# A change to a kernel

A Trainium2 kernel in raw Bass. Each change is traced through the code before it is run; then its result is given, and at the end why.

## The inputs

From the reference program:

~~~python
D_MODEL = 1024
BATCH = 1
SEQ = 1024
DEPTH = 2
CHUNK = 64
BRANCH_WIDTH = D_MODEL // 2
N_BRANCHES = 4
HEAD_DIM = 64
N_Q_HEADS = BRANCH_WIDTH // HEAD_DIM
N_KV_HEADS = 2
Q_PER_KV = N_Q_HEADS // N_KV_HEADS
KV_WIDTH = N_KV_HEADS * HEAD_DIM
WINDOW = 128
WINDOW_CHUNKS = WINDOW // CHUNK
ROPE_THETA = 10000.0
POOL_WINDOWS = (2, 4, 8, 16)
N_POOL_GROUPS = len(POOL_WINDOWS)
POOL_GROUP = BRANCH_WIDTH // N_POOL_GROUPS
SGU_CHUNK = 128
N_SGU_GROUPS = 4
SGU_GROUP = BRANCH_WIDTH // N_SGU_GROUPS
CONV_WIDTH = 31
EPS = 1e-6
_SIZES = (
    BRANCH_WIDTH, KV_WIDTH, KV_WIDTH, BRANCH_WIDTH,
    BRANCH_WIDTH, BRANCH_WIDTH,
    BRANCH_WIDTH, BRANCH_WIDTH, BRANCH_WIDTH,
    BRANCH_WIDTH, BRANCH_WIDTH, BRANCH_WIDTH,
    N_BRANCHES * D_MODEL,
)
IN_WIDTH = int(sum(_SIZES))
SPLIT_POINTS = tuple(int(v) for v in np.cumsum(_SIZES)[:-1])
kernel_name = "hybrid_parallel_gated_streaming_block"
_drawn_inputs = setup_inputs
def setup_inputs(seed: int = 0) -> dict:
    key = jax.random.key(seed)
    ks = jax.random.split(key, 20)
    f32 = jnp.float32
    nrm = lambda k, shape, s: jax.random.normal(k, shape, f32) * s
    L, W = DEPTH, BRANCH_WIDTH
    return {
        "x": nrm(ks[0], (BATCH, SEQ, D_MODEL), 1.0),
        "norm_g": 1.0 + nrm(ks[1], (L, D_MODEL), 0.05),
        "w_in": nrm(ks[2], (L, D_MODEL, IN_WIDTH), D_MODEL ** -0.5),
        "q_norm_g": 1.0 + nrm(ks[3], (L, HEAD_DIM), 0.05),
        "k_norm_g": 1.0 + nrm(ks[4], (L, HEAD_DIM), 0.05),
        "attn_sinks": nrm(ks[5], (L, N_Q_HEADS), 0.5),
        "pool_mix": nrm(ks[6], (L, N_POOL_GROUPS, POOL_GROUP, POOL_GROUP), POOL_GROUP ** -0.5),
        "pool_scale": 1.0 + nrm(ks[7], (L, W), 0.1),
        "sgu_ln_g": 1.0 + nrm(ks[8], (L, W), 0.05),
        "sgu_ln_b": nrm(ks[9], (L, W), 0.02),
        "sgu_w": nrm(ks[10], (L, N_SGU_GROUPS, SGU_CHUNK, SGU_CHUNK), SGU_CHUNK ** -0.5),
        "sgu_b": 1.0 + nrm(ks[11], (L, N_SGU_GROUPS, SGU_CHUNK), 0.1),
        "conv_w": nrm(ks[12], (L, CONV_WIDTH, W), CONV_WIDTH ** -0.5),
        "conv_b": nrm(ks[13], (L, W), 0.02),
        "conv_ln_g": 1.0 + nrm(ks[14], (L, W), 0.05),
        "conv_ln_b": nrm(ks[15], (L, W), 0.02),
        "w_branch": nrm(ks[16], (L, N_BRANCHES, W, D_MODEL), W ** -0.5),
        "w_out": nrm(ks[17], (L, D_MODEL, D_MODEL), D_MODEL ** -0.5),
    }
def setup_inputs(seed=0):
    import zlib
    import numpy as np
    out = dict(_drawn_inputs(seed))
    spreads = {}
    factors = {'q_norm_g': 8.0,
     'k_norm_g': 8.0,
     'attn_sinks': 8.0,
     'sgu_ln_g': 3.358,
     'sgu_ln_b': 7.84,
     'conv_b': 5.627,
     'conv_ln_g': 3.896,
     'conv_ln_b': 8.0}
    for name, (base, spread) in spreads.items():
        noise = np.random.default_rng([zlib.crc32(name.encode()), seed]).standard_normal(out[name].shape)
        drawn = base * np.exp(spread * noise) if base else spread * noise
        out[name] = __import__('jax').numpy.asarray(drawn.astype(out[name].dtype))
    for name, factor in factors.items():
        out[name] = (out[name] * factor).astype(out[name].dtype)
    return out
~~~

## The kernel

This version passes the check below. Parts that the changes do not touch are left out, as marked.

~~~python
from contextlib import ExitStack
import concourse.bass as bass
from concourse import mybir
from concourse.alu_op_type import AluOpType as ALU
F32 = mybir.dt.float32
F32R = mybir.dt.float32r
ACT = mybir.ActivationFunctionType
AX = mybir.AxisListType
P = 128
LAYERS = 2
D = 1024
SEQ = 1024
W = 512
HD = 64
CHUNK = 64
NCHUNK = SEQ // CHUNK
KT = D // P
WT = W // P
TT = SEQ // P
HALF = 512
TAPS = 31
PADC = TAPS + 1
SW = PADC + SEQ
# ... lines 24 to 29 left out
UK = 4
# ... lines 31 to 65 left out
def schedule():
# ... lines 67 to 75 left out
    for name, n in STAGES:
        merge = name in MERGES
        for i in range(n):
# ... lines 79 to 100 left out
            if merge:
                last[form[name, i, "bA"]] = step[name, i, "B12"]
                last[form[name, i, "bB"]] = max(step[name, i, "B21"], step[name, i, "B22"])
# ... lines 104 to 113 left out
def hybrid_block(nc, x, wstream, cols, rows, sgu_wt, pool_mix, rope, ident_in, edge_in, x_rows, out):
    ctx = ExitStack()
    with ctx:
        cursor = [(nc.sbuf_base + 31) // 32 * 32]
        def place(name, shape, dt, at=None):
            n = 4
            for v in shape[1:]:
                n *= v
            if at is None:
                at = cursor[0]
                cursor[0] = at + (n + 31) // 32 * 32
                assert cursor[0] <= nc.sbuf_usable_end, (name, cursor[0], nc.sbuf_usable_end)
            return nc.alloc_sbuf_tensor_at(name, shape, dt, offset=at)
        def sem(name):
            return ctx.enter_context(nc.semaphore(name))
# ... lines 129 to 134 left out
        OPERAND = {"p1": S_B11, "p6": S_F6, "p5": S_F5, "p2": S_B21, "p7": S_F7, "p3": S_B22, "p4": S_F4}
        at_b = cursor[0]
        bhi = place("bhi", [P, WT, SEQ], F32R)
        at_oc = cursor[0]
        blo = place("blo", [P, WT, SEQ], F32R)
        oc = place("oc", [P, WT, SEQ], F32, at_oc)
# ... lines 141 to 147 left out
        pt2 = place("pt2", [P, PW], F32, at_b + 8064)
        pt3 = place("pt3", [P, PW], F32, at_b + 12224)
        raw = place("raw", [P, RAWS, UW], F32)
        wsum = place("wsum", [P, 2, UW], F32)
# ... lines 152 to 157 stand in the diff
        v1 = place("v1", [P, HALF], F32)
        y1 = place("y1", [P, HALF], F32)
        at_m = cursor[0]
        s1 = place("s1", [P, HALF], F32)
        pmix = [place("pmix0", [P, 2, P], F32, at_t), place("pmix1", [P, 2, P], F32, at_m)]
        at_p = cursor[0]
        prev = place("prev", [P, 4, HALF], F32)
        at_s = cursor[0]
# ... lines 166 to 168 left out
        sgt = place("sgt", [P, WT, P], F32, at_z + 16384)
# ... lines 170 to 172 left out
        spreads = place("spreads", [P, SEQ], F32, at_z + 12288)
        sumsq = place("sumsq", [P, SEQ], F32, at_z)
# ... lines 175 to 177 left out
        vt = place("vt", [P, TT, P], F32, at_s)
# ... lines 179 to 181 left out
        kt = place("kt", [P, SEQ], F32, at_z)
# ... lines 183 to 187 left out
        vst = place("vst", [P, 2, P], F32, at_s + 4096)
        pt1 = place("pt1", [P, PW], F32, at_p)
        pt = [pt0, pt1, pt2, pt3]
        pool1 = place("pool1", [P, PW], F32, at_p + 4160)
        pool2 = place("pool2", [P, PW], F32, at_p + 8320)
# ... lines 193 to 198 stand in the diff
        stq = place("stq", [P, 2, 96], F32, at_s + 4096)
        stv = place("stv", [P, TT, 2, 6], F32, at_t + 8192)
        mv = place("mv", [P, TT, 2], F32)
        rstd = place("rstd", [P, 2, TT], F32)
        allp = place("allp", [P, LAYERS, C_N], F32)
        rms = place("rms", [P, TT], F32)
# ... lines 205 to 211 stand in the diff
        BANK_AP = dict(a=acc[:, 0, 0:HALF], b=acc[:, 0, HALF:SEQ], c=acc[:, 1, 0:HALF], d=acc[:, 1, HALF:SEQ])
        qd = nc.dram_tensor("qd", (TT, P, W), F32).ap()
        rd = nc.dram_tensor("rd", (LAYERS, TT, P), F32).ap()
# ... lines 215 to 288 left out
        p_turned = sem("p_turned")
        pt_ready = sem("pt_ready")
        pv_done = sem("pv_done")
        o_ready = sem("o_ready")
# ... lines 293 to 298 stand in the diff
        d_sumsq = sem("d_sumsq")
        d_var = sem("d_var")
        d_root = sem("d_root")
        d_normed = sem("d_normed")
# ... lines 303 to 322 left out
        def tile_bank(t):
            return (acc, aux)[t // 4][:, t % 4 // 2, t % 2 * HALF:(t % 2 + 1) * HALF]
        def kv_banks(c):
            return aux[:, c, :].rearrange("p (t c) -> p t c", c=2 * P)
# ... lines 327 to 331 left out
        def bank_n(L, bank, key, k=0):
# ... lines 333 to 341 left out
        def adds_before(L, st):
            return L * 8 + {"MC": 0, "MA": 0, "MB": 4, "MD": 8}[st]
# ... lines 344 to 375 left out
        def load_rows(queue, L):
            queue.dma_start(rowb[:], rows[L:L + 1, :].partition_broadcast(P)).then_inc(rows_loaded, 16)
            queue.dma_start(sgt[:], sgu_wt[L]).then_inc(rows_loaded, 16)
# ... lines 379 to 381 left out
        def _(sp):
# ... lines 383 to 392 left out
            def store_blocks(L, st, i):
                for n, q in enumerate(BLOCKS):
                    bank = BANK_OF[q]
                    sp.wait_ge(taken[bank], bank_n(L, bank, (st, i), {"B11": 2, "B12": 3, "B22": 3, "B21": 3}[q]))
# ... lines 397 to 428 left out
            for L in range(LAYERS):
# ... lines 430 to 503 left out
                sp.wait_ge(step_done, stepped(L, "MD", 3, "B22"))
# ... lines 505 to 516 left out
        def _(pool):
# ... lines 518 to 531 left out
            def add(out, a, b, done):
                nc.gpsimd.tensor_tensor(out, a, b, ALU.add).then_inc(done, 1)
            def add_block(L, st, i, q):
                n = BLOCKS.index(q)
                bank = BANK_OF[q]
                pool.wait_ge(taken[bank], bank_n(L, bank, (st, i), {"B11": 2, "B12": 3, "B22": 3, "B21": 3}[q]))
# ... lines 538 to 543 left out
            for L in range(LAYERS):
# ... lines 545 to 548 left out
                for st, n in STAGES:
                    for i in range(n):
# ... lines 551 to 556 left out
                        pool.wait_ge(lo_made, split(L, st, i, "p1") - 1)
# ... lines 558 to 572 left out
                        pool.wait_ge(lo_made, split(L, st, i, "p5"))
# ... lines 574 to 584 left out
        def _(pe):
            def three(dst, hi, lo, slot, kt0, first, last, cols=slice(0, HALF), resumed=False):
                for k in range(UK):
                    wh = whi[:, slot, k * P:(k + 1) * P]
                    wl = wlo[:, slot, k * P:(k + 1) * P]
                    for n, (w, m) in enumerate(((wh, hi), (wh, lo), (wl, hi))):
                        mm = nc.tensor.matmul(dst, w, m[:, kt0 + k, cols], start=first and k == 0 and n == 0,
                                              stop=last and k == UK - 1 and n == 2, skip_group_check=resumed)
                return mm
            def pair(L, st, i, between=None):
                between = between or {}
                for q in PROD + (blocks(st, i) if st in MERGES else ()):
# ... lines 597 to 601 left out
                    if (st, i) == ("U", 0) and q in ("p6", "p5", "p7", "p4"):
                        pe.wait_ge(form_ready, L * 8 + {"p5": 2, "p7": 4, "p6": 6, "p4": 8}[q])
                    if (st, i) == ("O", 1) and q in ("p6", "p5", "p7", "p4"):
                        pe.wait_ge(mix_ready, mix_n(L, {"p6": "F6", "p5": "F5", "p7": "F7", "p4": "F4"}[q], 3))
                    pe.wait_ge(lo_made, split(L, st, i, name))
                    pe.wait_ge(taken[bank], bank_n(L, bank, (st, i), TAKEN_BEFORE[q]))
                    if q in PROD:
                        s = OPERAND[q]
                        mm = three(BANK_AP[bank], fhi[s], flo[s], slot, 0, q not in ("p2", "p4"), True,
                                   resumed=q in ("p2", "p4"))
                    else:
# ... lines 613 to 615 left out
                        mm = three(BANK_AP[bank], bhi, blo, slot, 0, True, True, slice(t * HALF, (t + 1) * HALF))
                    mm.then_inc(step_done, 1)
            def token_major(L, name, n, between=None):
                per = KT // n
                width = W // per
                for k in range(n):
# ... lines 622 to 630 left out
                    for n_tile, (kx, tile) in enumerate(work):
# ... lines 632 to 643 left out
                        if name == "KV":
                            dst = aux[:, tile // 4, tile % 4 * width:(tile % 4 + 1) * width]
# ... lines 646 to 648 left out
                        for e in range(per):
                            kk = kx * per + e
                            s = (X_SLOT if name == "VS" else H_SLOT)[kk // UK, tile // 4]
                            at = slice(tile % 4 * P, (tile % 4 + 1) * P)
                            w_at = slice(e * width, (e + 1) * width)
                            for m, (h, w) in enumerate(((fhi, whi), (flo, whi), (fhi, wlo))):
                                mm = nc.tensor.matmul(dst, h[s][:, kk % UK, at], w[:, slot, w_at],
                                                      start=kk == 0 and m == 0 and (name != "KV" or tile % 2 == 0),
                                                      stop=kk == KT - 1 and m == 2, skip_group_check=name == "KV")
                        if n_tile == 3 and k == n - 1 and name != "KV":
                            mm.then_inc(half_done, 1)
                        if tile == 3:
                            mm.then_inc(step_done, 1)
                    if between and k in between:
                        between[k]()
            def token_sums(L):
                pe.wait_ge(taken["d"], L * BANK_N["d"])
                pe.wait_ge(xsq_added, 2 * (KT - 1))
                for n in range(TT):
                    mm = nc.tensor.matmul(acc[:, 1, HALF + n:HALF + n + 1], sumsq[:, n * P:(n + 1) * P],
                                          ones[:, 0:1], start=True, stop=True)
                mm.then_inc(tok_summed, 1)
            def row_sums(L):
                pe.wait_ge(bias_made, 2 * L + 1)
                pe.wait_ge(q_taken, 4 * L + 4)
                nc.tensor.matmul(acc[:, 1, 0:HALF], ones[:], sgt[:].rearrange("p g i -> p (g i)"),
                                 start=True, stop=True).then_inc(row_summed, 1)
            def sgu_mix(L, groups):
                pe.wait_ge(vs_ready, 2 * TT * (L + 1))
                if groups[0] == 0:
                    pe.wait_ge(q_taken, 4 * L + 4)
                    pe.wait_ge(bias_made, 2 * L + 2)
                else:
                    pe.wait_ge(kv_taken, 4 * L + 4)
                for g in groups:
                    dst = (acc, aux)[g // 2][:, g % 2, :]
                    for n in range(TT):
                        mm = nc.tensor.matmul(dst[:, n * P:(n + 1) * P], vs[g // 2][:, g % 2, n, :],
                                              sgt[:, g, :], start=True, stop=True)
                    mm.then_inc(sgu_mixed, 1)
            def turn_q(L, n):
# ... lines 690 to 694 left out
                for e, t in enumerate(tiles):
                    for j in range(WT):
                        mm = nc.tensor.transpose(aux[:, n % 2, e * HALF + j * P:e * HALF + (j + 1) * P],
                                                 rotq[:, t, j * P:(j + 1) * P], ident[:])
                mm.then_inc(turned, 1)
            def turn_k(L):
                pe.wait_ge(turn_taken, 9 * L + 6)
                pe.wait_ge(roped, 6 * L + 6)
                for t in range(TT):
                    mm = nc.tensor.transpose(aux[:, 0, t * P:(t + 1) * P], krot[t // 4][:, t % 4, :], ident[:])
                mm.then_inc(turned, 1)
            def scores(L, m):
# ... lines 707 to 712 left out
                for e in range(2):
                    for jp in range(2):
                        n = 2 * e + jp
                        for g in range(2):
                            rows_g = slice(g * HD, (g + 1) * HD)
                            keys = ks[rows_g, :] if e == 0 else kt[rows_g, m * P:(m + 1) * P]
                            mm = nc.tensor.matmul(aux[:, 0, g * HALF + n * P:g * HALF + (n + 1) * P],
                                                  qs[rows_g, m % 2, e, 2 * jp:2 * jp + 2, :],
                                                  keys, start=True, stop=True)
                mm.then_inc(scored, 1)
            def turn_probs(L, m):
# ... lines 724 to 726 left out
                for n in range(8):
                    mm = nc.tensor.transpose(aux[:, 1, n * P:(n + 1) * P], prob[:, n, :], ident[:])
                mm.then_inc(p_turned, 1)
            def weigh_values(L, m):
                pe.wait_ge(pt_ready, L * TT + m + 1)
                for e in range(2):
                    for g in range(2):
                        n = 4 * g + 2 * e
                        v = vst[:, m % 2, g * HD:(g + 1) * HD] if e == 0 else vt[:, m, g * HD:(g + 1) * HD]
                        mm = nc.tensor.matmul(aux[g * HD:(g + 1) * HD, 1, e * 4 * CHUNK:(e + 1) * 4 * CHUNK], v,
                                              probt[:, n:n + 2, :], start=True, stop=True)
                mm.then_inc(pv_done, 1)
            def fold(L, i, names):
                pe.wait_ge(mix_loaded[i], 16 * (L + 1))
                for q in names:
# ... lines 742 to 746 left out
                    at = (n - 1) % 2 * HALF
                    for k in range(UK):
                        mm = nc.tensor.matmul(aux[:, 0, at + k * P:at + (k + 1) * P],
# ... lines 750 to 768 stand in the diff
                    pe.wait_ge(lo_made, split(L, "O", 0, q))
                    slot = (L * FORMS + FORM["O", 0, q]) % SLOTS
                    for t in range(2):
                        operand = ("B11", "B12") if half == 0 else ("B21", "B22")
                        if tile == 0:
                            pe.wait_ge(mix_ready, mix_n(L, operand[t], 3))
                        bank = FIRST_BANK[tile, t]
                        if half == 0:
                            pe.wait_ge(taken[bank], bank_n(L, bank, ("O", 0)))
                        s = MIX_SLOT[operand[t]]
                        three(BANK_AP[bank], fhi[s], flo[s], slot, 0, half == 0, half == 1).then_inc(step_done, 1)
            pe.wait_ge(consts_made, 1)
            for _ in range(WARMUP):
                nc.tensor.matmul(acc[:, 1, 0:P], ones[:], ones[:], start=True, stop=True)
            for L in range(LAYERS):
                token_major(L, "VS", 8)
                token_major(L, "Q", 8)
                token_major(L, "KV", 4, {0: lambda L=L: row_sums(L), 2: lambda L=L: sgu_mix(L, (0, 1))})
                pe.wait_ge(sgu_taken, 4 * L + 2)
                pair(L, "U", 0, {"p7": lambda L=L: sgu_mix(L, (2, 3))})
                pair(L, "U", 1, {"p2": lambda L=L: (pe.wait_ge(ident_loaded, 16), turn_q(L, 0)),
                                  "p4": lambda L=L: turn_q(L, 1)})
                pair(L, "ZC", 0, {"p6": lambda L=L: turn_q(L, 2), "p2": lambda L=L: turn_q(L, 3)})
                pair(L, "ZC", 1, {"p1": lambda L=L: turn_k(L)})
                for i in range(4):
# ... lines 794 to 800 left out
                    pair(L, "MC", i, {"p1": before_first,
                                      "p2": lambda L=L, i=i: turn_probs(L, 2 * i),
                                      "p4": before_last,
                                      "B22": lambda L=L, i=i: turn_probs(L, 2 * i + 1)})
                for i in range(4):
                    pair(L, "GLU", i, {"p1": lambda L=L: weigh_values(L, 7)} if i == 0 else None)
# ... lines 807 to 811 left out
                                  "B11": lambda L=L: fold(L, 0, ("w22", "w12"))})
                pair(L, "P", 0, {"p7": lambda L=L: fold(L, 1, ("w11", "w21")),
                                 "p2": lambda L=L: fold(L, 1, ("w22", "w12"))})
                pair(L, "P", 1)
# ... lines 816 to 822 stand in the diff
                for i in range(4):
                    pair(L, "MD", i)
                first_out(L)
                for i in range(1, 4):
                    pair(L, "O", i)
        @block.scalar
        def _(act):
            def copy(dst, src):
                return nc.scalar.activation(dst, src, ACT.Copy)
            def high(f):
# ... lines 833 to 840 left out
                if name in ("p6", "p5", "p7", "p3"):
                    act.wait_ge(sums_made, sum_n(L, key[0], key[1], {"p5": 1, "p6": 2, "p7": 3, "p3": 4}[name]))
# ... lines 843 to 846 left out
                else:
                    unit = {"p1": "w11", "p2": "w12", "p4": "w22"}.get(name, name)
# ... lines 849 to 854 left out
                copy(whi[:, f % SLOTS, :], src).then_inc(hi_made, 1)
# ... lines 856 to 868 left out
            def rms_stage(L):
# ... lines 870 to 873 left out
                nc.scalar.activation(rms[:], acc[:, 1, HALF:HALF + TT] if L else rms[:], ACT.Sqrt, bias=epst[:],
# ... lines 875 to 889 left out
            def h_rounded(L, k):
                act.wait_ge(step_done, stepped(L, "VS", k))
                for t in range(2):
                    act.wait_ge(h_scaled, (L * KT + k) * 2 + t + 1)
                    copy(fhi[H_SLOT[k // UK, t]][:, k % UK, :], x_block(k, t)).then_inc(h_hi, 1)
# ... lines 895 to 899 left out
            def form_rounded(L, n):
# ... lines 901 to 903 left out
                copy(fhi[slot][:, at, :], src[:, at, :]).then_inc(form_hi, 1)
            def begin_pair(L, st, i, after=None):
                act.wait_ge(step_done, stepped(L, st, i, "p1"))
                copy(xs[:, i % 2, :], BANK_AP["a"]).then_inc(taken["a"], 1)
# ... lines 908 to 917 left out
            def squash_first(L, st, i, func):
                act.wait_ge(step_done, stepped(L, st, i, "p2"))
# ... lines 920 to 925 left out
            def branch_rounded(L, st, i, q, src):
# ... lines 927 to 929 left out
                else:
                    act.wait_ge(gate_mul, (L * 4 + GATES.index(st)) * 6 + 3 * i + ("C22", "C12", "C21").index(q) + 1)
# ... lines 932 to 934 left out
                copy(bhi[:, j, at], product).then_inc(b_hi, 1)
            def take_folded(L, i, names):
                for q in names:
# ... lines 938 to 941 left out
                    copy(raw[:, u % RAWS, :], aux[:, 0, at:at + HALF]).then_inc(folded, 1)
# ... lines 943 to 958 left out
            def merge_pair(L, st, i, after=None):
                after = after or {}
                begin_pair(L, st, i, after)
                squash(L, st, i, "C22", ACT.Sigmoid)
                next_high(L, st, i, "p7")
                if "p7" in after:
                    after["p7"]()
                squash_first(L, st, i, ACT.Sigmoid)
                next_high(L, st, i, "p2")
                if "p2" in after:
                    after["p2"]()
                squash(L, st, i, "C12", ACT.Sigmoid)
                if "p3" in after:
                    after["p3"]()
                next_high(L, st, i, "p3")
                if "c21" in after:
                    after["c21"]()
                squash(L, st, i, "C21", ACT.Sigmoid)
                if "C21" in after:
                    after["C21"]()
                next_high(L, st, i, "p4")
                if "p4" in after:
                    after["p4"]()
                next_high(L, st, i, "bA")
                if "bA" in after:
                    after["bA"]()
                next_high(L, st, i, "bB")
# ... lines 986 to 1000 left out
            def square_k(L, t):
                nc.scalar.activation(krot[t][:], kv_banks(t)[:, :, 0:P], ACT.Square).then_inc(squared, 1)
                copy(vt[:, 4 * t:4 * t + 4, :], kv_banks(t)[:, :, P:2 * P]).then_inc(kv_taken, 1)
# ... lines 1004 to 1025 left out
            def take_turned_k(L):
                act.wait_ge(turned, 5 * L + 5)
                copy(kt[:], aux[:, 0, :]).then_inc(turn_taken, 1)
            def stage_keys(L, m):
# ... lines 1030 to 1039 left out
                copy(vst[CHUNK:P, m % 2, :], vt[CHUNK:P, (m - 1) % TT, :]).then_inc(staged, 1)
# ... lines 1041 to 1049 left out
            def mix_rounded(L, q, ds):
# ... lines 1051 to 1054 left out
                for e in ds:
# ... lines 1056 to 1062 left out
                    copy(fhi[MIX_SLOT[q]][:, e, :], mix_part(q, e)).then_inc(mix_hi, 1)
# ... lines 1064 to 1084 left out
            for L in range(LAYERS):
# ... lines 1086 to 1157 left out
                def plain_pair(st, i, first=None, after=None):
                    begin_pair(L, st, i, after)
                    for q in ("p7", "p2", "p3", "p4"):
                        if q == "p2" and first:
                            act.wait_ge(step_done, stepped(L, st, i, "p2"))
# ... lines 1163 to 1167 left out
                plain_pair("U", 1, None, {"p2": lambda L=L: take_turned_q(L, 0), "p4": lambda L=L: take_turned_q(L, 1)})
                gate_pair(L, "ZC", 0, branch_c, {"p6": lambda L=L: take_turned_q(L, 2),
                                                 "p2": lambda L=L: take_turned_q(L, 3)})
                gate_pair(L, "ZC", 1, branch_c, {"p1": lambda L=L: take_turned_k(L),
                                                 "p6": lambda L=L: stage_keys(L, 0)})
                for i in range(4):
                    merge_pair(L, "MC", i, {"p1": lambda L=L, i=i: exps(L, 2 * i),
                                            "c21": lambda L=L, i=i: exps(L, 2 * i + 1)})
                for i in range(4):
# ... lines 1177 to 1179 left out
                    next_high(L, "GLU", i, "p2")
# ... lines 1181 to 1185 left out
                for i in range(3):
                    merge_pair(L, "MA", i)
                merge_pair(L, "MA", 3, {"p3": lambda L=L: take_folded(L, 0, ("w11", "w21")),
                                        "C21": lambda L=L: take_folded(L, 0, ("w22", "w12"))})
                for i in range(2):
                    def first(i=i):
                        copy(pt[tile_of("P", i, 0)][:, POOL_PAD:POOL_PAD + HALF], BANK_AP["a"]).then_inc(taken["a"], 1)
                    plain_pair("P", i, first, None if i else {
                        "p5": lambda L=L: take_folded(L, 1, ("w11", "w21")),
# ... lines 1195 to 1197 left out
                def squares(js):
                    for j in js:
                        act.wait_ge(d_centred, L * WT + j + 1)
                        if j >= 2:
# ... lines 1202 to 1207 stand in the diff
                                         scale=1.0 / W).then_inc(d_root, 1)
                def swish(js):
                    for j in js:
                        act.wait_ge(d_normed, L * WT + j + 1)
                        nc.scalar.activation(conv[:, j, PADC:SW], conv[:, j, PADC:SW], ACT.Silu,
# ... lines 1213 to 1220 stand in the diff
                for i in range(3):
                    merge_pair(L, "MD", i)
                def mixes(*groups):
                    for q, ds in groups:
                        mix_rounded(L, q, ds)
                merge_pair(L, "MD", 3, {"p1": lambda: mixes(("B11", range(4))),
                                        "p7": lambda: mixes(("F5", range(4))),
                                        "p2": lambda: mixes(("B21", (0, 1))),
                                        "p3": lambda: mixes(("B22", (0, 1))),
                                        "C21": lambda: mixes(("B12", range(4))),
                                        "bA": lambda: mixes(("B21", (2, 3)), ("B22", (2,)))})
# ... lines 1232 to 1246 left out
                mixes(("B22", (3,)))
# ... lines 1248 to 1262 left out
                for i in range(1, 4):
                    begin_pair(L, "O", i, {"p1": lambda: square_x(0, 1), "p6": lambda: mixes(("F4", range(4))),
                                           "p5": lambda: square_x(2, 3)} if i == 1 else
                               {"p6": lambda i=i: next_rounded(i, "p6", (0, 1)),
                                "p5": lambda i=i: next_rounded(i, "p6", (2, 3))})
                    next_high(L, "O", i, "p7")
                    new_x(4 * i)
                    next_high(L, "O", i, "p2")
# ... lines 1271 to 1281 left out
        def _(dve):
# ... lines 1283 to 1286 left out
            def sub(out, a, b):
                return nc.vector.tensor_tensor(out, a, b, ALU.subtract)
            def scaled(out, a, s, b, op):
                return nc.vector.scalar_tensor_tensor(out=out, in0=a, scalar=s, in1=b, op0=ALU.mult, op1=op)
            def square_added(n):
# ... lines 1292 to 1296 left out
                dve.drain()
# ... lines 1298 to 1309 left out
            def h_rest(L, k, t):
                dve.wait_ge(h_hi, (L * KT + k) * 2 + t + 1)
                s = H_SLOT[k // UK, t]
                sub(flo[s][:, k % UK, :], x_block(k, t), fhi[s][:, k % UK, :].bitcast(F32)).then_inc(h_ready, 1)
# ... lines 1314 to 1333 left out
            def form_rest(L, n):
# ... lines 1335 to 1337 left out
                sub(flo[slot][:, at, :], src[:, at, :], fhi[slot][:, at, :].bitcast(F32)).then_inc(form_ready, 1)
# ... lines 1339 to 1344 left out
            def mean_squares(L, n):
                t0, nt, nh = CHUNKS[n]
                _, _, squares = rope_view(n)
# ... lines 1348 to 1351 left out
            def normalise(L, n):
# ... lines 1353 to 1358 left out
                dve.drain()
# ... lines 1360 to 1363 left out
            def rotate_steps(L, n):
# ... lines 1365 to 1372 left out
                def first():
                    dve.drain()
# ... lines 1375 to 1379 left out
                def third():
                    dve.drain()
# ... lines 1382 to 1398 left out
            def sum_v(L, st, i):
                dve.wait_ge(step_done, stepped(L, st, i, "p5"))
                dve.drain()
                add(v1[:], xs[:, i % 2, :], BANK_AP["c"]).then_inc(taken["c"], 1)
            def sum_22(L, st, i, dst):
                dve.wait_ge(step_done, stepped(L, st, i, "p7"))
                dve.drain()
                scaled(dst, v1[:], -1.0, BANK_AP["d"], ALU.subtract).then_inc(taken["d"], 1)
            def sum_12(L, st, i, dst):
                dve.wait_ge(step_done, stepped(L, st, i, "p3"))
                dve.drain()
                return add(dst, v1[:], BANK_AP["c"])
            def sum_21(L, st, i, dst):
                dve.wait_ge(step_done, stepped(L, st, i, "p4"))
                dve.drain()
                return scaled(dst, xs[:, i % 2, :], -1.0, BANK_AP["d"], ALU.subtract)
            convf = conv[:].rearrange("p s t -> p (s t)")
            def taps(L, n0, n1):
                for n in range(n0, min(n1, WT * TAPS)):
# ... lines 1418 to 1421 left out
                    dve.drain()
# ... lines 1423 to 1427 left out
            def gate(L, st, i, q, src):
                r, t = {"C11": (0, 0), "C22": (1, 1), "C12": (0, 1), "C21": (1, 0)}[q]
                dve.wait_ge(squashed, squash_n(L, st, i, ("C22", "C11", "C12", "C21").index(q) + 1))
# ... lines 1431 to 1433 left out
                dst, done = (s, taken["a"]) if q == "C11" else (z, gate_mul)
                if st == "ZB":
                    scaled(dst, s, allp[:, L, C_PS + j:C_PS + j + 1], z, ALU.mult).then_inc(done, 1)
                else:
                    mul(dst, z, s).then_inc(done, 1)
            def gate_rest(L, st, i, q, src):
# ... lines 1440 to 1444 left out
                dve.drain()
                if q == "C11":
                    sub(blo[:, j, at], src(j)[:, at], bhi[:, j, at].bitcast(F32)).then_inc(gated, 1)
                else:
                    bank = {"C22": "b", "C12": "c", "C21": "d"}[q]
                    sub(blo[:, j, at], BANK_AP[bank], bhi[:, j, at].bitcast(F32)).then_inc(taken[bank], 1)
# ... lines 1451 to 1484 left out
            def merge_block(L, st, i, q):
# ... lines 1486 to 1497 left out
                else:
                    dve.wait_ge(squashed, squash_n(L, st, i, {"B22": 1, "B12": 2, "B21": 3}[q]))
# ... lines 1500 to 1502 left out
                else:
# ... lines 1504 to 1510 left out
                    dve.drain()
                    add(merged_block(d, t), merged_block(d, t), BANK_AP[bank]).then_inc(taken[bank], 1)
            def merge_sums(L, st, i, between):
# ... lines 1514 to 1522 left out
                for n, q in enumerate(blocks(st, i)):
                    between[4 + n]()
                    merge_block(L, st, i, q)
            def nothing():
                return None
            def row_max(L, m):
                dve.wait_ge(scored, L * TT + m + 1)
                sc = aux[:, 0, :].rearrange("p (n k) -> p n k", k=P)
                if m == 0:
# ... lines 1532 to 1534 left out
                    dve.drain()
                nc.vector.tensor_reduce(st[:, MAXS, :], sc, AX.X, ALU.max)
                dve.drain()
                scaled(st[:, NMAX, :], st[:, MAXS, :], -SCALE, nsink[:], ALU.min)
                dve.drain()
                sub(st[:, SDIFF, :], st[:, NMAX, :], nsink[:]).then_inc(rowmax, 1)
            def prob_norm(L, m):
                dve.wait_ge(probs_ready, L * TT + m + 1)
                add(st[:, DEN, :], st[:, PSUM_, :], st[:, ESINK, :])
                dve.drain()
                nc.vector.reciprocal(st[:, RDEN, :], st[:, DEN, :])
                dve.drain()
                mul(prob[:], prob[:], st[:, RDEN, :].unsqueeze(2).to_broadcast([P, 8, P])).then_inc(normed, 1)
            def take_probs(L, m):
                dve.wait_ge(p_turned, L * TT + m + 1)
                nc.vector.tensor_copy(probt[:].rearrange("p n q -> p (n q)"), aux[:, 1, :]).then_inc(pt_ready, 1)
            def take_o(L, m):
# ... lines 1552 to 1554 left out
                nc.vector.tensor_copy(ost[:, m % 2, :, :].rearrange("p n (e q) -> p e n q", e=2),
                                      aux[:, 1, 0:8 * CHUNK].rearrange("p (e n q) -> p e n q", e=2, n=4)
                                      ).then_inc(o_ready, 1)
            def pool_steps(L, j):
                w = POOL_W[j]
                levels = [pt[j]] + [(pool1, pool2)[e % 2] for e in range(w.bit_length() - 1)]
                def doubled(e):
                    src, dst, shift = levels[e], levels[e + 1], 1 << e
                    dve.drain()
                    add(dst[:, POOL_PAD:], src[:, POOL_PAD:], src[:, POOL_PAD - shift:POOL_PAD - shift + SEQ])
                def finished():
                    total = levels[-1]
                    dve.drain()
                    mul(ptmp[:], total[:, POOL_PAD:2 * POOL_PAD], edge[:, j, :])
                    scaled(oc[:, j, :], total[:, POOL_PAD:], 1.0 / w, pt[j][:, POOL_PAD:], ALU.subtract)
                    dve.drain()
                    sub(oc[:, j, 0:POOL_PAD], ptmp[:], pt[j][:, POOL_PAD:2 * POOL_PAD])
                return [lambda e=e: doubled(e) for e in range(len(levels) - 1)] + [finished]
            def branch_c(j):
                return oc[:, j, :]
            def branch_d(j):
# ... lines 1576 to 1581 stand in the diff
                if k == 4:
                    norms(0)
                for t in (1, 0):
                    x_rest(0, k, t)
            cv = [conv[:, j, PADC:SW] for j in range(WT + 1)]
            for L in range(LAYERS):
# ... lines 1588 to 1590 left out
                def row_bias():
                    dve.wait_ge(row_summed, L + 1)
                    for g in range(WT):
                        bias = rowb[:, R_BS + g * P:R_BS + (g + 1) * P]
                        op = scaled(bias, acc[:, 1, g * P:(g + 1) * P],
# ... lines 1596 to 1599 left out
                nc.vector.memset(sgt[CHUNK:P, :, 0:CHUNK], 0.0).then_inc(bias_made, 1)
# ... lines 1601 to 1605 left out
                dve.drain()
# ... lines 1607 to 1609 left out
                for _ in range(2):
                    dve.drain()
# ... lines 1612 to 1617 left out
                dve.drain()
                mul(rstd[:, 1, :], rstd[:, 1, :], rms[:])
                dve.drain()
# ... lines 1621 to 1629 left out
                for n in range(4, 8):
                    form(L, n)
                    form_rest(L, n - 4)
                    dve.drain()
# ... lines 1634 to 1655 left out
                def last_mixes():
                    dve.drain()
                    mix_taken(L, 2)
                    mix_taken(L, 3)
                for i in range(2):
# ... lines 1661 to 1669 left out
                    dve.drain()
                    mul(b_[:, HALF:SEQ], b_[:, HALF:SEQ], BANK_AP["b"]).then_inc(taken["b"], 1)
                    turns[2]()
                    dve.wait_ge(step_done, stepped(L, "U", i, "p2"))
                    mul(a_[:, 0:HALF], a_[:, 0:HALF], BANK_AP["a"]).then_inc(taken["a"], 1)
                    sum_12(L, "U", i, BANK_AP["c"])
                    dve.drain()
                    mul(a_[:, HALF:SEQ], a_[:, HALF:SEQ], BANK_AP["c"]).then_inc(taken["c"], 1)
                    sum_21(L, "U", i, BANK_AP["d"])
                    dve.drain()
# ... lines 1680 to 1685 left out
                dve.drain()
# ... lines 1687 to 1710 left out
                for i in range(4):
# ... lines 1712 to 1727 left out
                    mul(hid[:, HALF:SEQ], y1[:], BANK_AP["c"]).then_inc(taken["c"], 1)
                    sum_21(L, "GLU", i, BANK_AP["d"]).then_inc(taken["d"], 1)
                    dve.wait_ge(taken["a"], bank_n(L, "a", ("GLU", i), 2))
                    dve.drain()
# ... lines 1732 to 1756 left out
                for n in range(4):
                    dve.wait_ge(m_added[n], 16 * adds_before(L, "MB"))
# ... lines 1759 to 1782 left out
                dve.drain()
                gate_pair(L, "ZB", 1, branch_c, at, CONV_ZB)
                at += CONV_ZB
                merge_sums(L, "MB", 0, tap_slots(at, WT * TAPS - at))
                def centre(j):
                    scaled(cv[j], aux[:, 0, :], -1.0 / W, cv[j], ALU.add).then_inc(d_centred, 1)
                def conv_sum(a, b, done=None):
                    dve.drain()
# ... lines 1791 to 1802 stand in the diff
                    centre(1)
                def rest_there():
                    centre(2)
# ... lines 1806 to 1812 stand in the diff
                    nc.vector.reciprocal(cv[WT][:, at], cv[WT][:, at])
                def normal(js):
                    dve.drain()
                    for j in js:
                        mul(cv[j], cv[j], cv[WT]).then_inc(d_normed, 1)
                merge_sums(L, "MB", 3, (nothing, lambda: invert(0), lambda: invert(1), lambda: invert(2),
                                        lambda: invert(3), lambda: normal((0, 1)), lambda: normal((2, 3)), nothing))
# ... lines 1820 to 1822 left out
                def mix_rest(q, ds):
                    for e in ds:
                        dve.wait_ge(mix_hi, L * MIX_COUNT + MIX_HI.index((q, e)) + 1)
                        dve.drain()
                        s = MIX_SLOT[q]
                        sub(flo[s][:, e, :], mix_part(q, e), fhi[s][:, e, :].bitcast(F32)
                            ).then_inc(mix_ready, 1)
                def mix_form(q, ds):
                    for e in ds:
                        dve.drain()
                        dst = mix_part(q, e)
                        if q == "F5":
                            op = sub(dst, merged_block(e, 0), merged_block(e, 1))
                        elif q == "F7":
                            op = sub(dst, merged_block(e + 4, 1), dst)
# ... lines 1838 to 1842 left out
                for i in range(3):
                    merge_sums(L, "MD", i, (nothing,) * 8)
                all4, low2, high2 = range(4), (0, 1), (2, 3)
                mix_rest("B11", low2)
                merge_sums(L, "MD", 3, (lambda: mix_rest("B11", high2), lambda: mix_form("F5", low2),
                                        lambda: (mix_form("F5", high2), mix_rest("F5", low2)),
                                        lambda: mix_rest("B21", low2), lambda: mix_rest("B22", low2),
                                        lambda: mix_rest("B12", low2), lambda: mix_rest("B12", high2),
                                        lambda: mix_rest("F5", high2)))
                mix_rest("B21", high2)
                mix_rest("B22", high2)
# ... lines 1854 to 1878 left out
                for i in range(1, 4):
# ... lines 1880 to 1891 left out
                    dve.drain()
# ... lines 1893 to 1896 left out
                    dve.wait_ge(step_done, stepped(L, "O", i, "p2"))
# ... lines 1898 to 1901 left out
                    dve.drain()
# ... lines 1903 to 1907 left out
                    dve.drain()
                    sub(x_block(2 * i + 1, 0), x_block(2 * i + 1, 0), BANK_AP["d"]).then_inc(taken["d"], 1)
# ... lines 1910 to 1918 left out
    at = dict(zip(names, [sum(sizes[:i]) for i in range(len(sizes))]))
# ... lines 1920 to 1925 left out
    at, merge0 = column_tiles()
# ... lines 1927 to 2011 left out
~~~

## The check

Each version is built for the chip and then run in the instruction-level simulator with its race detector on. The run must end, and the outputs must be finite and agree with the reference within bounds. A version can fail by a data race, a semaphore race, a deadlock, NaN or inf, wrong values, a read of memory that it has not written, or a refusal by the build. The simulator fills memory that was never written with NaN and refuses most reads of bytes that still belong to an earlier tile.

## Change 1, to the kernel above

~~~diff
--- before.py
+++ after.py
@@ -152,6 +152,7 @@
         whi = place("whi", [P, SLOTS, UW], F32R)
         wlo = place("wlo", [P, SLOTS, UW], F32R)
         at_z = cursor[0]
+        at_conv = cursor[0]
         conv = place("conv", [P, WT + 1, SW], F32)
         at_t = cursor[0]
         xs = place("xs", [P, 2, HALF], F32)
@@ -193,6 +194,8 @@
         edge = place("edge", [P, WT, POOL_PAD], F32, at_p + 12480)
         ptmp = place("ptmp", [P, POOL_PAD], F32, at_p + 12736)
         csq = place("csq", [P, SEQ], F32, at_s)
+        csum_hi = place("csum_hi", [P, SEQ], F32R, at_s)
+        csum_lo = place("csum_lo", [P, SEQ], F32R, at_conv + 4 * (WT * SW + PADC))
         mx = [place(f"mx{d}", [P, SEQ], F32, at_z + 4096 * d) for d in range(5)]
         mx.append(place("mx5", [P, SEQ], F32, at_s))
         st = place("st", [P, 8, 8], F32)
@@ -205,7 +208,9 @@
         shift = place("shift", [P, TT], F32)
         nsink = place("nsink", [P, 8], F32)
         epst = place("epst", [P, 1], F32)
+        at_ones = cursor[0]
         ones = place("ones", [P, P], F32)
+        ones_r = place("ones_r", [P, P], F32R, at_ones)
         ident = place("ident", [P, P], F32)
         acc = ctx.enter_context(nc.psum_tensor("acc", [P, 2, SEQ], F32))
         aux = ctx.enter_context(nc.psum_tensor("aux", [P, 2, SEQ], F32))
@@ -293,6 +298,8 @@
         fold_done = sem("fold_done")
         folded = sem("folded")
         conv_summed = sem("conv_summed")
+        csum_high = sem("csum_high")
+        csum_low = sem("csum_low")
         d_mean = sem("d_mean")
         d_centred = sem("d_centred")
         d_squared = sem("d_squared")
@@ -750,19 +757,20 @@
                                               raw[:, u % RAWS, k * P:(k + 1) * P],
                                               pmix[i][:, int(q in ("w21", "w22")), :], start=True, stop=True)
                     mm.then_inc(fold_done, 1)
-            def ones_sum(src, p, done):
+            def conv_ones(done):
                 for t in range(2):
-                    mm = nc.tensor.matmul(aux[:, p, t * HALF:(t + 1) * HALF], ones[:],
-                                          src[:, t * HALF:(t + 1) * HALF], start=True, stop=True)
+                    at = slice(t * HALF, (t + 1) * HALF)
+                    nc.tensor.matmul(aux[:, 0, at], ones_r[:], csum_hi[:, at], start=True, stop=False)
+                    mm = nc.tensor.matmul(aux[:, 0, at], ones_r[:], csum_lo[:, at], start=False, stop=True)
                 mm.then_inc(done, 1)
             def conv_mean(L):
-                pe.wait_ge(conv_summed, L + 1)
+                pe.wait_ge(csum_low, 2 * L + 1)
                 pe.wait_ge(folded, 8 * (L + 1))
-                ones_sum(conv[:, WT, PADC:SW], 0, d_mean)
+                conv_ones(d_mean)
             def conv_var(L):
                 pe.wait_ge(d_centred, WT * (L + 1))
-                pe.wait_ge(d_sumsq, 3 * L + 3)
-                ones_sum(conv[:, WT, PADC:SW], 0, d_var)
+                pe.wait_ge(csum_low, 2 * L + 2)
+                conv_ones(d_var)
             def first_out(L):
                 for q in FIRST_OUT:
                     half, tile = {"w11": (0, 0), "w21": (0, 1), "w12": (1, 0), "w22": (1, 1)}[q]
@@ -816,7 +824,7 @@
                 for i in range(2):
                     pair(L, "ZB", i)
                 for i in range(4):
-                    between = {1: {"B12": lambda L=L: conv_mean(L)}, 2: {"B12": lambda L=L: conv_var(L)}}
+                    between = {1: {"B12": lambda L=L: conv_mean(L)}, 2: {"B22": lambda L=L: conv_var(L)}}
                     pair(L, "MB", i, between.get(i))
                 for i in range(2):
                     pair(L, "ZD", i)
@@ -1202,6 +1210,12 @@
                             act.wait_ge(d_sumsq, L * 3 + j - 1)
                         dst = conv[:, WT, PADC:SW] if j == 0 else csq[:]
                         nc.scalar.activation(dst, conv[:, j, PADC:SW], ACT.Square).then_inc(d_squared, 1)
+                def sum_high(n):
+                    if n == 0:
+                        act.wait_ge(conv_summed, L + 1)
+                    else:
+                        act.wait_ge(d_sumsq, 3 * L + 3)
+                    copy(csum_hi[:], conv[:, WT, PADC:SW]).then_inc(csum_high, 1)
                 def normal_root():
                     act.wait_ge(d_var, L + 1)
                     nc.scalar.activation(conv[:, WT, PADC:SW], aux[:, 0, :], ACT.Sqrt, bias=epst[:],
@@ -1213,8 +1227,9 @@
                                              bias=allp[:, L, C_CLB + j:C_CLB + j + 1],
                                              scale=allp[:, L, C_CLG + j:C_CLG + j + 1]).then_inc(d_act, 1)
                 merge_pair(L, "MB", 0)
-                merge_pair(L, "MB", 1)
-                merge_pair(L, "MB", 2, {"p1": lambda: squares((0, 1)), "p5": lambda: squares((2, 3))})
+                merge_pair(L, "MB", 1, {"p2": lambda: sum_high(0)})
+                merge_pair(L, "MB", 2, {"p1": lambda: squares((0, 1)), "p5": lambda: squares((2, 3)),
+                                        "C21": lambda: sum_high(1)})
                 merge_pair(L, "MB", 3, {"p1": normal_root, "bA": lambda: swish(range(4))})
                 for i in range(2):
                     gate_pair(L, "ZD", i, branch_d)
@@ -1576,6 +1591,8 @@
                 return conv[:, j, PADC:SW]
             nc.vector.memset(ones[:], 1.0)
             nc.vector.memset(epst[:], EPS)
+            dve.drain()
+            nc.vector.tensor_copy(ones_r[:], ones[:])
             nc.vector.memset(st[:], 0.0).then_inc(consts_made, 1)
             dve.wait_ge(cols_loaded, 16)
             for k in range(KT):
@@ -1791,12 +1808,16 @@
                     op = add(cv[WT], a, b)
                     if done is not None:
                         op.then_inc(done, 1)
+                def sum_low(n):
+                    dve.wait_ge(csum_high, 2 * L + n + 1)
+                    sub(csum_lo[:], cv[WT], csum_hi[:].bitcast(F32)).then_inc(csum_low, 1)
                 def add_square(j):
                     dve.wait_ge(d_squared, L * WT + j + 1)
                     dve.drain()
                     add(cv[WT], cv[WT], csq[:]).then_inc(d_sumsq, 1)
                 merge_sums(L, "MB", 1, (lambda: conv_sum(cv[0], cv[1]), lambda: conv_sum(cv[WT], cv[2]),
-                                        lambda: conv_sum(cv[WT], cv[3], conv_summed)) + (nothing,) * 5)
+                                        lambda: conv_sum(cv[WT], cv[3], conv_summed), lambda: sum_low(0))
+                           + (nothing,) * 4)
                 def mean_there():
                     dve.wait_ge(d_mean, L + 1)
                     centre(0)
@@ -1806,7 +1827,7 @@
                     centre(3)
                 mean_there()
                 merge_sums(L, "MB", 2, (rest_there, lambda: add_square(1), lambda: add_square(2),
-                                        lambda: add_square(3)) + (nothing,) * 4)
+                                        lambda: add_square(3), nothing, lambda: sum_low(1)) + (nothing,) * 2)
                 def invert(e):
                     dve.wait_ge(d_root, L + 1)
                     at = slice(e * 256, (e + 1) * 256)
~~~

### Trace

1. The hunks, in order.
 - `at_conv` names the start of `conv`, and no byte moves.
 - `csum_hi` is F32R `[P, SEQ]` at `at_s`. `csum_lo` is F32R `[P, SEQ]` at `at_conv + 4 * (WT * SW + PADC)`.
 - `ones_r` is an F32R tensor at `at_ones`.
 - Two semaphores are added: `csum_high` and `csum_low`.
 - PE: `ones_sum` becomes `conv_ones`, with two F32R matmuls per bank of `aux[:, 0, :]`. The waits in `conv_mean` and `conv_var` change.
 - PE: `conv_var` moves from MB 2 "B12" to "B22".
 - ScalarE: `sum_high` is added at MB 1 "p2" and MB 2 "C21".
 - VectorE: a drain and a copy into `ones_r` are added. `sum_low(0)` goes into slot 3 of MB 1, and `sum_low(1)` into slot 5 of MB 2.

2. Addresses. `SW` = 32 + 1024 = 1056 and `WT` = 4, so `csum_lo` starts at `at_conv` + 4·(4224 + 32) = +17024 and ends at +21120. `conv` occupies 5·1056·4 = 21120 bytes. `csum_lo` is therefore exactly `conv[:, WT, PADC:SW]`, which is `cv[WT]`, and it stays in bounds. All three new tensors pass `at`, so the cursor does not move and SBUF does not grow.

3. `csum_hi` covers `at_s` to `at_s` + 4096. `prev` is 4·512·4 = 8192 bytes, so `at_s = at_p + 8192` and the range is `at_p` + 8192 to + 12288. It is shared with `csq`, `vt`, `mx5`, the last 128 bytes of `pool1` and part of `pool2` (`at_p` + 8320 to + 12480). `edge` at +12480, and `vst` and `stq` at `at_s` + 4096, lie outside.
 Could the earlier write at MB 1 catch `pool1`, `pool2` or `vt` alive? `act.wait_ge(conv_summed, L + 1)` puts the copy behind VectorE's third `conv_sum`. The pool branch in `oc` is consumed by `gate_pair(L, "ZB", 1, branch_c, ...)` before that, on the same engine. PE reads `vt` last in `weigh_values(L, 7)` in GLU 0, and ScalarE reaches this copy only after `step_done` of MB 1 p2. Both closed.

4. `ones_r` initialisation. `memset(ones)`, `memset(epst)`, `dve.drain()`, then `tensor_copy(ones_r, ones)`, then `memset(st).then_inc(consts_made, 1)`. The drain separates the copy from the memset it reads, which is needed because the Trainium skill's VectorE page says the automatic pipeline flush does not make a same-engine read-after-write safe.
 The copy is in place at identical addresses. The same skill's overlap warning about the two-port modes concerns partial overlap; here port 0 and port 1 each write only the elements they read. 1.0 is exact after rounding.
 PE reads nothing before `pe.wait_ge(consts_made, 1)`, posted by the last instruction of that in-order queue. It reads `ones_r` first in MB 1, behind many later VectorE increments.

5. First chain, L = 0. `conv_sum` in slots 0, 1, 2 leaves the total in `cv[WT]`, and the third makes `conv_summed` = 1. ScalarE waits for 1, copies to `csum_hi` and makes `csum_high` = 1. VectorE waits for 2·0 + 0 + 1 = 1, subtracts, and makes `csum_low` = 1. PE waits for 1.
 `sub(csum_lo[:], cv[WT], csum_hi[:].bitcast(F32))` overwrites its own first input element by element at the same address. ScalarE's read of `cv[WT]` is finished because `csum_high` posts on completion. VectorE's read of its own sum is ordered through `conv_summed` and `csum_high`, so the lack of a drain in `sum_low` does no harm.

6. Second chain, L = 0. `add_square(1..3)` raises `d_sumsq` to 3. `sum_high(1)` waits for 3 and copies over `csum_hi`. `csq` shares those bytes, and its last reader is `add_square(3)`, whose increment is the awaited one. `csum_high` = 2, `sum_low(1)` waits for 2, `csum_low` = 2, and `conv_var` waits for 2.
 In L = 1 the values are 3 and 4 on both semaphores, with `d_sumsq` 6 and `conv_summed` 2. Each new semaphore has one incrementing engine, so no wait can be met by a different producer.

7. Overwrites after PE reads. After `conv_mean`, `squares(0)` rewrites `cv[WT]` and `squares(1)` rewrites `csq`, which is `csum_hi`. Both wait on `d_centred`, which `centre` posts only after `dve.wait_ge(d_mean, L + 1)`, and `d_mean` follows the last of four in-order matmuls. After `conv_var`, `normal_root` rewrites `cv[WT]` behind `d_var`. Later mix use of `mx5` lies behind `d_root`. No read is left exposed.

8. PSUM. Each half of `aux[:, 0, :]` is 512 fp32, one bank. The groups are hi with `start=True`, then lo with `stop=True`, back to back, so each bank is finished before the next is started. The skill's PSUM rule on `first_mm` clearing only its own bank is kept. `conv_mean` keeps the `folded` wait and `conv_var` keeps `d_centred`, so neither writes under a reader. Stationary `[128, 128]` and moving `[128, 512]` are both F32R, and each buffer is filled by an instruction whose output is F32R.

9. Can MB 1 lock? ScalarE stops at "p2" until VectorE slot 2. By then ScalarE has issued C22's squash and `squash_first`. `sum_12` and `sum_21` need p3 and p4 products on PE, and the squashes of C12 and C21 come after those sums, not before. The body of `merge_sums` and the lookahead of `next_high` are left out. MD 3 prints the same pairing of "p2" on ScalarE with slot 3 on VectorE (`mixes(("B21", (0, 1)))`, `mix_rest("B21", low2)`). PE meets `conv_mean` only at "B12", after it has issued the p3 and p4 products.

10. Can MB 2 lock? `sum_high(1)` sits after the C21 squash and needs slot 3 only. `sum_low(1)` in slot 5 follows the first `merge_block`, which needs the first block from PE. PE would hang if `conv_var` came before that block.
 `last[form[name, i, "bA"]] = step[name, i, "B12"]` takes B12 as the final use of operand bA and `bB` serves B21 and B22, so the printed evidence makes it likely that B22 comes behind B11 and B12. PE then supplies the first block, VectorE passes slot 4's block and subtracts, and PE continues. MD 3 again has "C21" feeding slot 5. The exact body of `blocks` is left out.

11. Values. hi plus lo carries the sum in two rounded parts and the ones are exact, so the mean and variance lose almost nothing. `centre` still scales by -1/W and the root by 1/W. After `sum_low`, `cv[WT]` holds only the residue, but every later printed use rewrites it first: `squares(0)` with j == 0, then `normal_root`.

12. Weighing. The riskiest access is the in-place residue in `cv[WT]` together with the reuse of `csq` bytes by `csum_hi`. It is closed by `act.wait_ge(d_sumsq, 3 * L + 3)` and `dve.wait_ge(csum_high, 2 * L + n + 1)`. What remains is a hidden lock through the unprinted bodies of `merge_sums` and `next_high`, and nothing printed shows one. The forecast is a pass.

Verdict before the run: it passes the check (chance of passing: 80 in 100).

### Result

The version read memory that it had not written, or went out of bounds.

~~~text
RuntimeError: Attempt to read data for sbuf tensor ones_136 (id: 93) accessed memory that's potentially conflicting with
  - ones_r_137 (line 126, 
~~~

## Trying a fix

The message names a read through `ones` (`ones_136`, id 93) of bytes held by `ones_r` (`ones_r_137`); line 126 is attached to `ones_r` and the text is cut there. The change placed `ones_r` at `at_ones`, over all 512 bytes per partition of `ones`. `nc.vector.tensor_copy(ones_r[:], ones[:])` gives them to `ones_r`, yet the warmup matmuls, `token_sums` and `row_sums` still read `ones`. The warmup is likely the first refused read. Step 4 weighed equal values and ordering, not ownership. One tensor must own the constant. Owning it as F32R with `ones` a bitcast view serves every reader without SBUF growth. `st`, zeroed there anyway, can supply the 1.0 source. `csum_lo` and `csum_hi` need no mending: `conv[:, WT, PADC:SW]` and `csq` are rewritten before they are read again.

~~~diff
--- before.py
+++ after.py
@@ -209,7 +209,6 @@
         nsink = place("nsink", [P, 8], F32)
         epst = place("epst", [P, 1], F32)
-        at_ones = cursor[0]
-        ones = place("ones", [P, P], F32)
-        ones_r = place("ones_r", [P, P], F32R, at_ones)
+        ones_r = place("ones_r", [P, P], F32R)
+        ones = ones_r[:].bitcast(F32)
         ident = place("ident", [P, P], F32)
         acc = ctx.enter_context(nc.psum_tensor("acc", [P, 2, SEQ], F32))
@@ -1590,8 +1589,10 @@
             def branch_d(j):
                 return conv[:, j, PADC:SW]
-            nc.vector.memset(ones[:], 1.0)
+            nc.vector.memset(st[:], 1.0)
             nc.vector.memset(epst[:], EPS)
             dve.drain()
-            nc.vector.tensor_copy(ones_r[:], ones[:])
+            for half in range(2):
+                nc.vector.tensor_copy(ones_r[:, half * 64:(half + 1) * 64], st[:].rearrange("p a b -> p (a b)"))
+            dve.drain()
             nc.vector.memset(st[:], 0.0).then_inc(consts_made, 1)
             dve.wait_ge(cols_loaded, 16)
~~~

Only `ones_r` now owns the constant, so its plain and F32R readers agree. The two copies fill 64 columns each from the 8 × 8 elements of `st`, and both write F32R. The drains order them between the two memsets of `st`, and `consts_made` still reaches 1 last. No space is added. Remaining risks are slicing a bitcast view, and a lock or alias fault in the MB chain that this early failure hid; the printed order favours a pass. Chance of passing: 74 in 100.

The patched version passed the check.

The passing run bears out the conflict between the two names, and slicing the bitcast view worked; it does not show which read was refused, and the patched version was not run on a chip. "One tensor must own the constant" is too strong: separate bytes would also serve, if they fit. PE still reads 1.0 from one address, so the patch only quiets the check. It gives up no part of the change.

## Why change 1 failed

The check's own text supplies the rule: most reads of bytes that still belong to an earlier tile are refused. That the last write decides the owner is inferred: it fits the message, and it fits the other shared bytes, which are rewritten under a name before they are read under it. Before the change `ones` alone held its bytes, so no other name could take them. Only the checker is shown to object: both names hold 1.0 at one address, a drain orders memset and copy, and PE waits for `consts_made`. No run on a chip is shown.

The trace in hindsight. Step 4 left out the deciding question, though what it states about order and values holds. It asked who writes `ones_r` before its first read, and closed with PE reading `ones_r` "first in MB 1". It never asked who still reads `ones` afterwards. Three readers of `ones` were printed, the warmup, `token_sums` and `row_sums`, and no printed write of `ones` stands between the copy into `ones_r` and any of them.

Step 11 made the right test for the other alias: after `csum_lo` takes `cv[WT]`, `squares(0)` and `normal_root` rewrite it before its printed reads. The same test on `ones` would have decided the case.

Step 12 therefore ranked the wrong access as riskiest, and it was wrong that only a hidden lock remained. The lock feared in steps 9 and 10 did not occur in the patched version, which leaves that ordering alone.

To carry over. When a change places a second tensor over the bytes of one that stays in use, list every read of those bytes under the old name that follows a write under the new one, and find a write under the old name between the two. Equal values at the address do not satisfy this checker; a bitcast view of one tensor did here.
